# A change to a kernel

A Trainium2 kernel in Tile for eight cores. Each change is traced through the code before it is run; then its result is given, and at the end why.

## The inputs

From the reference program:

~~~python
D_MODEL = 1024
BATCH = 1
SEQ = 1024
DEPTH = 1
HEAD_DIM = 64
BLOCK_Q = 128
N_SB_HEADS = 4
DIL_PATTERNS = ((128, 1), (512, 4), (2048, 16))
N_DIL_GROUPS = len(DIL_PATTERNS)
N_DIL_HEADS = 4
N_FOX_HEADS = 4
N_DIFF_HEADS = 4
DIFF_QK_DIM = HEAD_DIM // 2
N_BRANCH = 4
BRANCH_WIDTH = 4 * HEAD_DIM
D_FF = 4 * D_MODEL
RMS_EPS = 1e-6
N_ALIBI = N_DIL_GROUPS * N_DIL_HEADS + N_DIFF_HEADS
SB_W = N_SB_HEADS * HEAD_DIM
DIL_W = N_DIL_GROUPS * N_DIL_HEADS * HEAD_DIM
FOX_W = N_FOX_HEADS * HEAD_DIM
DIFF_QK_W = N_DIFF_HEADS * 2 * DIFF_QK_DIM
DIFF_V_W = N_DIFF_HEADS * HEAD_DIM
GATE_W = N_BRANCH * D_MODEL
SPLIT_SIZES = (SB_W,) * 3 + (DIL_W,) * 3 + (FOX_W,) * 3 + (N_FOX_HEADS,) + (DIFF_QK_W, DIFF_QK_W, DIFF_V_W) + (GATE_W,)
D_IN = sum(SPLIT_SIZES)
SPLIT_OFFSETS = tuple(sum(SPLIT_SIZES[:i + 1]) for i in range(len(SPLIT_SIZES) - 1))
kernel_name = 'hybrid_gated_four_mixer_decoder'
_drawn_inputs = setup_float32
def setup_float32(seed: int = 0) -> dict:
    key = jax.random.key(0)
    ks = jax.random.split(key, 16)
    nrm = lambda k, shape, scale: jax.random.normal(k, shape, jnp.float32) * scale
    return {
        'x': nrm(ks[0], (BATCH, SEQ, D_MODEL), 1.0),
        'mix_norm_g': 1.0 + nrm(ks[1], (DEPTH, D_MODEL), 0.05),
        'w_in': nrm(ks[2], (DEPTH, D_MODEL, D_IN), D_MODEL ** -0.5),
        'b_forget': jax.random.uniform(ks[3], (DEPTH, N_FOX_HEADS), jnp.float32, 1.0, 4.0),
        'lambda_q1': nrm(ks[4], (DEPTH, DIFF_QK_DIM), 0.1),
        'lambda_k1': nrm(ks[5], (DEPTH, DIFF_QK_DIM), 0.1),
        'lambda_q2': nrm(ks[6], (DEPTH, DIFF_QK_DIM), 0.1),
        'lambda_k2': nrm(ks[7], (DEPTH, DIFF_QK_DIM), 0.1),
        'diff_norm_g': 1.0 + nrm(ks[8], (DEPTH, HEAD_DIM), 0.05),
        'w_branch': nrm(ks[9], (DEPTH, N_BRANCH, BRANCH_WIDTH, D_MODEL), BRANCH_WIDTH ** -0.5),
        'w_out': nrm(ks[10], (DEPTH, D_MODEL, D_MODEL), D_MODEL ** -0.5),
        'mlp_norm_g': 1.0 + nrm(ks[11], (DEPTH, D_MODEL), 0.05),
        'w_up': nrm(ks[12], (DEPTH, D_MODEL, D_FF), D_MODEL ** -0.5),
        'w_down': nrm(ks[13], (DEPTH, D_FF, D_MODEL), D_FF ** -0.5),
        'final_norm_g': 1.0 + nrm(ks[14], (D_MODEL,), 0.05),
    }
def setup_float32(seed=0):
    import zlib
    import numpy as np
    out = dict(_drawn_inputs(seed))
    spreads = {}
    factors = {'lambda_k1': 3.351, 'lambda_q2': 6.506, 'lambda_k2': 6.227, 'diff_norm_g': 2.957}
    for name, (base, spread) in spreads.items():
        noise = np.random.default_rng([zlib.crc32(name.encode()), seed]).standard_normal(out[name].shape)
        drawn = base * np.exp(spread * noise) if base else spread * noise
        out[name] = __import__('jax').numpy.asarray(drawn.astype(out[name].dtype))
    for name, factor in factors.items():
        out[name] = (out[name] * factor).astype(out[name].dtype)
    return out
def setup_inputs():
    return {k: jnp.asarray(v).astype(jnp.bfloat16) for k, v in setup_float32(0).items()}
~~~

## The kernel

This version passes the check below. Parts that the changes do not touch are left out, as marked.

~~~python
import numpy as np
import ml_dtypes
from concourse import mybir, bass
from concourse.replica_groups import get_dma_mask_from_physical, logical_to_physical_core_id
from concourse.libnrt import PhysicalAddress
AF = mybir.ActivationFunctionType
AL = mybir.AluOpType
AX = mybir.AxisListType
BF = mybir.dt.bfloat16
F32 = mybir.dt.float32
NEG = -1.0e30
KB = 1024
MASKS = ["Z0", "Z1", "Z2", "SC0", "Z3", "Z4", "Z5", "SC1", "TC0", "TC1", "ST0", "ST1", "SN0", "SN1",
         "D0S", "D0S_", "D0S__", "D0T", "D0T_", "D0T__", "D1Sp", "D1Sd", "D1Td", "D1Tp", "D2T", "D2S",
         "UGE", "UOX", "UXO", "MONE"]
MI = {n: i for i, n in enumerate(MASKS)}
def _bf(a):
    return np.asarray(a, dtype=np.float32).astype(ml_dtypes.bfloat16)
def _masks():
    out = np.zeros((2, 128, len(MASKS), 128), np.float32)
    a = np.arange(128)
    row, col = a[:, None], a[None, :]
    for r in range(2):
        def put(n, v):
            out[r, :, MI[n], :] = v
        def neg(ok):
            return np.where(ok, 0.0, NEG)
# ... lines 28 to 55 left out
def _pieces(v):
    v = np.asarray(v, np.float64)
    hi = v.astype(ml_dtypes.bfloat16).astype(np.float64)
    mid = (v - hi).astype(ml_dtypes.bfloat16).astype(np.float64)
    lo = (v - hi - mid).astype(ml_dtypes.bfloat16).astype(np.float64)
    return [hi, mid, lo]
# ... lines 62 to 85 left out
def _f32c():
    out = np.zeros((128, 132), np.float32)
    out[:, 0:128] = np.eye(128)
    out[0:4, 128:132] = np.triu(np.ones((4, 4)), 1)
    return out
def input_shard_spec():
    return {}
def kernel(tc, ins, outs):
    nc = tc.nc
    pe, act, dve, pool, sp = nc.tensor, nc.scalar, nc.vector, nc.gpsimd, nc.sync
    ET = mybir.EngineType
    GROUP = [list(range(8))]
# ... lines 98 to 105 left out
    DS = 32 ** -0.5
    with tc.sbuf_pool(name="cst", bufs=1) as cp, tc.sbuf_pool(name="main", bufs=1) as mp, \
            tc.psum_pool(name="ps", bufs=1) as pp:
        def bank(shape, dt=F32, name="T", tag="T"):
            return pp.tile(shape, dt, name=name, tag=tag, bufs={"T": 3, "O": 2, "gp": 1, "S": 2}[tag])
        def mt(shape, dt, name, off, bufs=1, tag=None):
            return mp.tile(shape, dt, name=name, tag=tag or name, bufs=bufs, offset=int(off * KB))
        xt = mt([128, 4, 1024], BF, "xt", 0)
        idt = cp.tile([128, 128], BF, name="idt")
        ident = idt[:]
        gT = cp.tile([128, 8], BF, name="gT")
        W = mt([128, 8, 14, 64], BF, "W", 16)
        WV = mt([128, 8, 257], BF, "WV", 30)
        WG = mt([128, 8, 768], BF, "WG", 42.25)
# ... lines 120 to 125 left out
        def xload(j):
            sp.dma_start(out=xt[:, j, :], in_=xv[bass.ds(pr, 1), j].rearrange("o i d -> (o i) d"))
        for j in range(2):
            xload(j)
        def wcol(dst, base):
            sp.dma_start(out=dst, in_=w_in[:, :, bass.ds(ph * 64 + base, 64)])
        for s, base in enumerate((512, 2304, 3584, 4356)):
            wcol(WV[:, :, s * 64:(s + 1) * 64], base)
# ... lines 134 to 139 left out
        QA = mt([128, 5, 512], BF, "QA", 74.25)
        SBQ = mt([64, 512], BF, "SBQ", 80.25)
        KA = mt([128, 8, 512], BF, "KA", 66.25)
        SBK = mt([64, 2, 512], BF, "SBK", 81.25)
        mk = cp.tile([128, len(MASKS), 128], BF, name="mk")
        def M(n, w=1):
            return mk[:, MI[n]:MI[n] + w, :].rearrange("p m c -> p (m c)")
# ... lines 147 to 156 left out
        bfg = cp.tile([128, 1], BF, name="bfg")
        sp.dma_start(out=bfg[:], in_=ins["b_forget"][0:1, bass.ds(ph, 1)].broadcast_to([128, 1]))
        fc = cp.tile([128, 132], F32, name="fc")
        sp.dma_start(out=fc[:], in_=c_f[:, :])
        identf, upper = fc[:, 0:128], fc[0:4, 128:132]
        ab = cp.tile([4, 2], F32, name="ab")
        sp.dma_start(out=ab[:], in_=c_ab[bass.ds(pr, 1)].rearrange("a o c -> (a o) c").broadcast_to([4, 2]))
        zero = cp.tile([128, 512], BF, name="zero")
        man = tc.manual_schedule(engines={ET.PE, ET.Activation, ET.DVE, ET.Pool, ET.SP})
        man.__enter__()
        pool.memset(zero[:], 0.0)
        def spin(n):
            for m in range(n):
                pe.matmul(bank([128, 512], name="spin", tag=("O", "gp")[m % 2])[:], lhsT=zero[:, 0:128], rhs=zero[:], start=True, stop=True)
        spin(14)
        mhalf = cp.tile([128, 8], F32, name="mhalf")
        pool.memset(mhalf[:], -0.5)
        warm = cp.tile([128, 1], F32, name="warm")
        act.activation(warm[:], mhalf[:, 0:1], AF.Square)
        Vt = mt([128, 8, 4, 66], BF, "Vt", 83.25)
        pool.memset(Vt[:], 1.0)
        V12 = mt([128, 2, 4, 66], BF, "V12", 87.5)
        pool.memset(V12[:], 1.0)
        pool.memset(mk[:, 0:3], 0.0)
        pool.memset(mk[:, 4:7], 0.0)
        hT = mt([128, 8, 512], BF, "hT", 34.25)
        gF = cp.tile([128, 8], F32, name="gF")
        dve.tensor_copy(gF[:], gT[:])
        ss = cp.tile([128, 4], F32, name="ss")
        rs = cp.tile([128, 4], F32, name="rs")
        fl = cp.tile([128, 8], F32, name="fl")
        def square(t):
            sq = mt([128, 1024], BF, "sq", 120.75, bufs=2)
            act.activation(sq[:], xt[:, t, :], AF.Square, accum_out=ss[:, t:t + 1])
        def stat(t):
            dve.tensor_scalar(ss[:, t:t + 1], ss[:, t:t + 1], 1.0 / 1024, 1e-6, AL.mult, AL.add)
            pool.tensor_tensor(rs[:, t:t + 1], ss[:, t:t + 1], mhalf[:, 0:1], AL.pow)
        def scale(t):
            dve.tensor_scalar(xt[:, t, :], xt[:, t, :], rs[:, t:t + 1], None, AL.mult)
            ta = bank([128, 5, 128], BF, name="ta")
            tb = bank([128, 3, 128], BF, name="tb", tag="S")
            for k in range(8):
                pe.transpose(ta[:, k, :] if k < 5 else tb[:, k - 5, :], xt[:, t, k * 128:(k + 1) * 128], ident)
            return ta, tb
        def evac(t, tp):
            c = slice(t * 128, (t + 1) * 128)
            dve.tensor_tensor(hT[:, 0:5, c], tp[0][:], gT[:, 0:5].unsqueeze(2).broadcast_to([128, 5, 128]), AL.mult)
            for k in range(5, 8):
                act.activation(hT[:, k, c], tp[1][:, k - 5, :], AF.Copy, scale=gF[:, k:k + 1])
        def vproj(t):
            pv = bank([128, 257], name="pv", tag="O")
            for k in range(8):
                pe.matmul(pv[:], lhsT=hT[:, k, t * 128:(t + 1) * 128], rhs=WV[:, k, :],
                          start=k == 0, stop=k == 7)
            act.activation(Vt[:, t, :, 0:64], pv[:, 0:256].rearrange("p (m c) -> p m c", c=64), AF.Copy)
            act.activation(fl[:, t:t + 1], pv[:, 256:257], AF.Copy)
        tps = {}
        def khalf(ps, t0):
            c = slice(t0 * 128, t0 * 128 + 256)
            for k in range(8):
                pe.matmul(ps[:, c], lhsT=W[:, k, 2:4, :].rearrange("p s c -> p (s c)"), rhs=hT[:, k, c],
                          start=k == 0 and t0 == 0, stop=k == 7, skip_group_check=True)
# ... lines 219 to 241 left out
        def proj(slots, tag="T"):
            ps = bank([128, 512], name="pj", tag=tag)
            for k in range(8):
                pe.matmul(ps[:], lhsT=W[:, k, 2 * slots:2 * slots + 2, :].rearrange("p s c -> p (s c)"), rhs=hT[:, k, :],
                          start=k == 0, stop=k == 7)
            return ps
        def perm(ap, c):
            return ap.rearrange("p (m c) -> p c m", c=c)
        SBKf = SBK[:].rearrange("p a c -> p (a c)")
        KF = KA[:].rearrange("p s c -> p (s c)")
        spt = mt([128, 8, 512], BF, "spt", 88.75)
        def zstep(S):
            j0 = S % 4
            w = 512 - 128 * j0
            z = bank([128, 512], name="z", tag="O")
            pe.matmul(z[:, 0:w], lhsT=SBKf[:, S * 128:(S + 1) * 128], rhs=SBQ[:, j0 * 128:512], start=True, stop=True)
            s = spt[:, S, 0:w]
            act.activation(s, z[:, 0:w], AF.Softplus)
            pool.tensor_tensor(s[:, 0:128], s[:, 0:128], M(f"ST{S // 4}"), AL.mult)
        ps = kps
        act.activation(SBK[:, 0, :], ps[0:64, :], AF.Copy)
        act.activation(KA[0:64, 0, :], ps[64:128, :], AF.Copy)
        ps = proj(3, "S")
# ... lines 265 to 269 left out
        with tc.collective(replica_groups=GROUP, shared_outs=[m[0] for m in moves], sems=1, stream="pair") as cc:
            for arm in tc.SwitchCoreId([ET.Pool], n=512):
                peer = logical_to_physical_core_id(arm.logical ^ 1, arm.node_id_4)
                pa = PhysicalAddress.from_phys(peer, node_id=arm.node_id_4)
                mask = get_dma_mask_from_physical(int(arm) % 128, peer)
                for dst, src in moves:
                    cc.remote_dma(dst, src, remote_sem=cc.sems[0], pid=pa.pnc, routing_id=pa.rid, dma_engine_mask=mask)
            cc.wait_inc(cc.sems[0], 16 * len(moves), acquire=[m[0] for m in moves])
        pool.memset(WG[0:1, 0, 0:1], 0.0)
        sp.dma_start(out=WG[:], in_=w_in[:, :, bass.ds(ph * 1024 + 4612, 768)])
        sp.dma_start(out=WG2[:], in_=w_in[:, :, bass.ds(ph * 1024 + 5380, 256)])
        lamv = cp.tile([128, 4, 32], BF, name="lamv")
        for n, nm_ in enumerate(("lambda_q1", "lambda_k1", "lambda_q2", "lambda_k2")):
            sp.dma_start(out=lamv[:, n, :], in_=ins[nm_][0:1, :].broadcast_to([128, 32]))
        dg = cp.tile([128, 64], BF, name="dg")
        sp.dma_start(out=dg[:], in_=ins["diff_norm_g"][0:1, :].broadcast_to([128, 64]))
        g2T = cp.tile([128, 8], BF, name="g2T")
        sp.dma_start(out=g2T[:], in_=ins["mlp_norm_g"][0].rearrange("(k p) -> p k", p=128))
        xl = cp.tile([128, 1024], BF, name="xl")
        sp.dma_start(out=xl[:], in_=ins["x"][0, bass.ds(pid * 128, 128), :])
        nm = cp.tile([128, 6, 4], BF, name="nm")
        nmp = cp.tile([128, 3, 2, 2], BF, name="nmp")
        junk = cp.tile([128, 512], BF, name="junk")
        tm = cp.tile([128, 12], F32, name="tm")
        MZ = M("Z0", 8).rearrange("p (o c) -> p o c", o=2)
        def masked_max(out, scores, mask, init=3.0e38):
            n = [int(v) for v in scores.shape[1:]]
            jk = junk[:, 0:int(np.prod(n))]
            if len(n) == 2:
                jk = jk.rearrange("p (a b) -> p a b", a=n[0])
            dve.tensor_tensor_reduce(jk, scores, mask, -1.0, init, AL.add, AL.min, out)
        def maxrow(slot, tag="T"):
            mr = bank([1, 512], name="mr", tag=tag)
            for j in range(4):
                pe.matmul(mr[0:1, j * 128:(j + 1) * 128], lhsT=nm[:, slot, j:j + 1], rhs=ident, start=True, stop=True)
            return mr
        def smax_diff():
            for j in range(4):
                w = (j + 1) * 128
                m = MZ[:, :, 512 - w:512]
                for part in range(1 if j < 2 else 2):
# ... lines 311 to 318 left out
                    for c in range(2):
# ... lines 320 to 324 left out
                        else:
                            masked_max(q_, tiles[c][:, 0:w], m[:, 1], t_)
                    yield
        def setmax_diff():
            mrs = [maxrow(1), maxrow(2)]
            act.activation(QA[32:33, 4, :], mrs[0][0:1, :], AF.Copy)
            dve.tensor_copy(QA[96:97, 4, :], mrs[1][0:1, :])
        ps = proj(0)
        act.activation(SBQ[:], ps[0:64, :], AF.Copy, scale=0.125)
        act.activation(QA[0:64, 0, :], ps[64:128, :], AF.Copy, scale=0.125)
        ps = proj(2)
# ... lines 336 to 340 left out
        ps = proj(4)
# ... lines 342 to 347 left out
        nbf = cp.tile([128, 1], F32, name="nbf")
        pool.tensor_scalar(nbf[:], bfg[:], -1.0, None, AL.mult)
        fsp = cp.tile([128, 8], F32, name="fsp")
        act.activation(fsp[:], fl[:], AF.Softplus, scale=-1.0, bias=nbf[:])
        ps = proj(5)
        dve.tensor_copy(KA[0:64, 4, :].rearrange("p (c m) -> p c m", c=2), perm(ps[0:64, :], 2))
        act.activation(KA[0:64, 5, :].rearrange("p (c m) -> p c m", c=8), perm(ps[64:128, :], 8), AF.Copy)
        next(sdiff)
        zstep(4)
        zstep(5)
        next(sdiff)
        ftp = bank([4, 2, 128], F32, name="ftp", tag="gp")
        for o in range(2):
            pe.matmul(ftp[:, o, :], lhsT=fsp[:, 4 * o:4 * o + 4], rhs=identf, start=True, stop=True)
        fo = cp.tile([4, 2, 128], F32, name="fo")
        fg = cp.tile([4, 128], F32, name="fg")
        fcum = cp.tile([4, 128], F32, name="fcum")
        fone = cp.tile([4, 128], F32, name="fone")
        pool.memset(fone[:], 1.0)
        dve.tensor_copy(fo[:], ftp[:])
        pool.tensor_tensor(fg[:], fo[:, 0, :], fo[:, 1, :], AL.add)
        dve.tensor_tensor_scan(fcum[:], fone[:], fg[:], 0.0, AL.mult, AL.add)
        ps = proj(6)
        VT = mt([128, 512], BF, "VT", 96.75)
        act.activation(VT[0:64, :].rearrange("p (c m) -> p c m", c=2), perm(ps[0:64, :], 2), AF.Copy)
        act.activation(VT[64:128, :].rearrange("p (c m) -> p c m", c=8), perm(ps[64:128, :], 8), AF.Copy)
        next(sdiff)
        zstep(6)
        zstep(7)
        warm = cp.tile([1, 1], F32, name="warm")
        act.activation(warm[:], fone[0:1, 0:1], AF.Exp)
        off2 = (None, 0, 384, 640)
        foff = cp.tile([4, 1], F32, name="foff")
        cn = cp.tile([4, 2, 128], F32, name="cn")
        pc = cp.tile([4, 3, 2, 128], BF, name="pc")
        def cumulate():
            fof = bank([4, 1], name="fof")
            pe.matmul(fof[:], lhsT=upper, rhs=fcum[:, 127:128], start=True, stop=True)
            dve.tensor_copy(foff[:], fof[:])
            dve.tensor_scalar(fcum[:], fcum[:], foff[:], None, AL.add)
            for o in range(2):
                dve.scalar_tensor_tensor(cn[:, o, :], fo[:, 1 - o, :], ab[:, o:o + 1], fcum[:], AL.mult, AL.add)
            yield
            for n in range(3):
                pool.tensor_copy(pc[:, n], cn[:])
                if n < 2:
                    pool.tensor_tensor(cn[:], cn[:], pc[:, n], AL.subtract)
                for o in range(2):
                    sp.dma_start(out=KA[65 + n:66 + n, 2 * o, :].rearrange("p (j c) -> p j c", c=128), in_=pc[:, n, o, :])
                yield
        wo = mt([128, 8, 1024], BF, "wo", 126.75)
        wov = ins["w_out"][0].rearrange("(k p) d -> p k d", p=128)
        sp.dma_start(out=wo[:, 0:4], in_=wov[:, 0:4])
        mrow = cp.tile([1, 512], F32, name="mrow")
        Y = mt([128, 4, 4, 64], BF, "Y", 118.75)
        rec = cp.tile([128, 4, 4], F32, name="rec")
        G = mt([128, 8, 6, 64], BF, "G", 102.75)
        def smax_dense(slot, ks):
            for j in range(4):
                w = (j + 1) * 128
                m = MZ[:, :, 512 - w:512]
                S = None
                for o in range(2):
                    if S is None or j >= 2:
                        S, c = bank([128, 512], name="S", tag="S"), 0
                    k0 = (ks + 2 * o) * 512
                    pe.matmul(S[:, c:c + w], lhsT=QA[0:71, slot, j * 128:(j + 1) * 128], rhs=KF[0:71, k0:k0 + w],
                              start=c == 0, stop=o == 1 or j >= 2, skip_group_check=True)
                    c += w
                    if j < 2:
                        if o == 1:
                            masked_max(nm[:, slot, j:j + 1], S[:, 0:c].rearrange("p (o c) -> p o c", o=2), m)
                    elif o == 0:
                        masked_max(tm[:, 8 + j:9 + j], S[:, 0:w], m[:, 0])
                    else:
                        masked_max(nm[:, slot, j:j + 1], S[:, 0:w], m[:, 1], tm[:, 8 + j:9 + j])
                    if j >= 2 or o == 1:
                        yield
        def setmax(slot):
            mr = maxrow(slot)
            act.activation(QA[64:65, slot, :], mr[0:1, :], AF.Copy)
        def smax_dil():
            for j in range(4):
                S = bank([128, 512], name="S", tag="S")
                f0 = 0 if j else 64
                view = S[:, 0:384].rearrange("p (o c) -> p o c", o=2)[:, :, f0:192]
                keys = KA[0:71, 1:4:2, :][:, :, max(0, 128 * j - 64):128 * j + 128]
                mask = M("D0S", 3).rearrange("p (o c) -> p o c", o=2)[:, :, f0:192]
                pe.matmul(view, lhsT=QA[0:71, 1, j * 128:(j + 1) * 128], rhs=keys, start=True, stop=False,
                          skip_group_check=True)
                pe.matmul(S[:, 384:512], lhsT=QA[0:71, 3, j * 128:(j + 1) * 128],
                          rhs=KA[0:71, 5, j * 128:(j + 1) * 128], start=False, stop=True, skip_group_check=True)
                masked_max(nm[:, 3, j:j + 1], view, mask)
                masked_max(nm[:, 5, j:j + 1], S[:, 384:512], M("D2S"))
                yield
                c, b = j // 2, j % 2
                w = (b + 1) * 128
                S = bank([128, 512], name="S", tag="S")
                pe.matmul(S[:, 0:w], lhsT=QA[0:71, 2, j * 128:(j + 1) * 128],
                          rhs=KA[0:71, 4, c * 256:c * 256 + w], start=True, stop=True)
                masked_max(nm[:, 4, j:j + 1], S[:, 0:w], M("D1Sp", 2)[:, 256 - w:256])
                yield
        def setmax_dil():
            m0, m1, m2 = maxrow(3), maxrow(4, "S"), maxrow(5, "S")
            act.activation(mrow[:], m0[0:1, :], AF.Copy)
            dve.tensor_tensor(mrow[:].rearrange("o (m c) -> o m c", c=2), mrow[:].rearrange("o (m c) -> o m c", c=2),
                              m1[0:1, :].rearrange("o (c m) -> o m c", c=2), AL.min)
            dve.tensor_tensor(mrow[:].rearrange("o (m c) -> o m c", c=8), mrow[:].rearrange("o (m c) -> o m c", c=8),
                              m2[0:1, :].rearrange("o (c m) -> o m c", c=8), AL.min)
            dve.tensor_copy(QA[64:65, 1, :], mrow[:])
            act.activation(QA[64:65, 2, :].rearrange("o (c m) -> o c m", c=2), perm(mrow[:], 2), AF.Copy)
            dve.tensor_copy(QA[64:65, 3, :].rearrange("o (c m) -> o c m", c=8), perm(mrow[:], 8))
        def newP():
            return mt([128, 512], BF, "PT", 96.75, bufs=6)
        def pv_dense(O, P, S, mix, n):
            j0 = S % 4
            for j in range(j0, 4):
                pe.matmul(O[:, j, 0:n], lhsT=P[:, (j - j0) * 128:(j - j0 + 1) * 128], rhs=Vt[:, S, mix, 0:n],
                          start=S == 0 and j == j0, stop=False, skip_group_check=True)
        pend = []
        def drain(n):
            while len(pend) > n:
                pend.pop(0)()
        def pipelined(order, score, value, done=None, lag=3):
            for S in order:
                P = score(S)
                pend.append(lambda S=S, P=P: value(S, P))
                if S == order[-1] and done is not None:
                    pend.append(done)
                drain(lag)
                yield
        def attn_dense(slot, ks, mix, O, done):
            def score(S):
                j0 = S % 4
                w = 512 - 128 * j0
                T = bank([128, 512])
                pe.matmul(T[:, 0:w], lhsT=KA[0:71, ks + 2 * (S // 4), j0 * 128:(j0 + 1) * 128],
                          rhs=QA[0:71, slot, j0 * 128:512], start=True, stop=False)
                pe.matmul(T[:, 0:128], lhsT=ident, rhs=M(f"TC{S // 4}"), start=False, stop=True)
                P = newP()
                act.activation(P[:, 0:w], T[:, 0:w], AF.Exp)
                return P
            return pipelined(range(8), score, lambda S, P: pv_dense(O(), P, S, mix, 65), done)
        def attn_diff(Os, done):
            def score(S):
                j0 = S % 4
                w = 512 - 128 * j0
                Ts = [bank([128, 512]) for c in range(2)]
                for c in range(2):
                    rows = slice(64 * c, 64 * c + 36)
                    pe.matmul(Ts[c][:, 0:w], lhsT=KA[rows, 6 + S // 4, j0 * 128:(j0 + 1) * 128],
                              rhs=QA[rows, 4, j0 * 128:512], start=True, stop=False)
                Ps = []
                for c in range(2):
                    pe.matmul(Ts[c][:, 0:128], lhsT=ident, rhs=M(f"TC{S // 4}"), start=False, stop=True)
                    P = newP()
                    act.activation(P[:, 0:w], Ts[c][:, 0:w], AF.Exp)
                    Ps.append(P)
                return Ps
            def value(S, Ps):
                for c in range(2):
                    pv_dense(Os[c](), Ps[c], S, 3, 65)
            return pipelined(range(8), score, value, done, 2)
        def attn_sb(O, done):
            def score(S):
                j0 = S % 4
                w = 512 - 128 * j0
                T = bank([128, 512])
                pe.matmul(T[:, 0:w], lhsT=SBKf[:, S * 128:(S + 1) * 128], rhs=SBQ[:, j0 * 128:512], start=True, stop=False)
                pe.matmul(T[:, 0:128], lhsT=ident, rhs=M(f"SN{S // 4}"), start=False, stop=False)
                o = S // 4
                for o2 in range(2):
                    tri = "UGE" if o2 == o else "UXO" if o == 0 else "UOX"
                    pe.matmul(T[:, 0:w], lhsT=M(tri), rhs=spt[:, 4 * o2 + j0, 0:w], start=False, stop=j0 == 3 and o2 == 1)
                if j0 < 3:
                    pe.matmul(T[:, 128:w], lhsT=M("MONE"), rhs=sp2[:, off2[j0 + 1]:off2[j0 + 1] + w - 128],
                              start=False, stop=True)
                P = newP()
                act.activation(P[:, 0:w], T[:, 0:w], AF.Exp)
                return P
            return pipelined((0, 4, 1, 5, 2, 6, 3, 7), score, lambda S, P: pv_dense(O(), P, S, 0, 64), done)
        def attn_dil(OD, done):
            def score0(S):
                j0, o = S % 4, S // 4
                w = 192 if j0 < 3 else 128
                T = bank([128, 512], tag="ST"[S % 2])
                pe.matmul(T[:, 0:w], lhsT=KA[0:71, 1 + 2 * o, j0 * 128:(j0 + 1) * 128],
                          rhs=QA[0:71, 1, j0 * 128:j0 * 128 + w], start=True, stop=True)
                dve.tensor_tensor(T[:, 0:w], T[:, 0:w], M("D0T", 3)[:, o * 192:o * 192 + w], AL.add)
                P = newP()
                act.activation(P[:, 0:w], T[:, 0:w], AF.Exp)
                return P
            def score1(b):
                w = 256 if b % 2 == 0 else 128
                T = bank([128, 512], tag="ST"[b % 2])
                pe.matmul(T[:, 0:w], lhsT=KA[0:71, 4, b * 128:(b + 1) * 128], rhs=QA[0:71, 2, b * 128:b * 128 + w],
                          start=True, stop=False, skip_group_check=True)
                pe.matmul(T[:, 256:384], lhsT=KA[0:71, 5, b * 128:(b + 1) * 128], rhs=QA[0:71, 3, b * 128:(b + 1) * 128],
                          start=False, stop=True, skip_group_check=True)
                P = newP()
                dst, src, cap = P[:, 0:384], T[:, 0:384], M("D1Td", 3)
                if w == 128:
                    dst, src = (v[:, 0:512].rearrange("p (a c) -> p a c", a=2)[:, :, 0:128] for v in (P, T))
                    cap = mk[:, MI["D1Td"]:MI["D1Td"] + 3:2, :]
                dve.tensor_tensor(src, src, cap, AL.add)
                act.activation(dst, src, AF.Exp)
                return P
            def value(s, P):
                D = OD()
                if s < 8:
                    j0 = s % 4
                    w = 192 if j0 < 3 else 128
                    pe.matmul(D[0:65, j0 * 128:j0 * 128 + w], lhsT=Vt[:, s, 1, 0:65], rhs=P[:, 0:w],
                              start=s == 0, stop=False, skip_group_check=True)
                    return
                b = s - 8
                c, mb = b // 2, b % 2
                w = 256 if mb == 0 else 128
                od1 = D[0:65, :].rearrange("v (m c) -> v c m", c=2)
                od2 = D[0:65, :].rearrange("v (m c) -> v c m", c=8)
                pe.matmul(od1[:, c, mb * 128:mb * 128 + w], lhsT=V12[:, 0, b, 0:65], rhs=P[:, 0:w],
                          start=False, stop=False, skip_group_check=True)
                pe.matmul(od2[:, 2 * b:2 * b + 2, :], lhsT=V12[:, 1, b, 0:65], rhs=P[:, 256:384],
                          start=False, stop=b == 3, skip_group_check=True)
            return pipelined(range(12), lambda s: score0(s) if s < 8 else score1(s - 8), value, done)
        def gates():
            for d in range(6):
                gp = bank([128, 512], name="gate", tag="O" if d in (1, 5) else "gp")
                for k in range(8):
                    pe.matmul(gp[:], lhsT=WG[:, k, d * 128:(d + 1) * 128], rhs=hT[:, k, :], start=k == 0, stop=k == 7)
                    if k == 7:
                        act.activation(G[:, :, d, :], gp[:].rearrange("p (s i) -> p s i", s=8), AF.Tanh, scale=0.5)
                    if k % 2 == 1:
                        yield
        gate = gates()
        class Lazy:
            def __init__(self, shape, name, tag="O"):
                self.a, self.t = (shape, name, tag), None
            def __call__(self):
                if self.t is None:
                    self.t = bank(self.a[0], name=self.a[1], tag=self.a[2])
                return self.t
        def fill(n):
            for _ in range(n):
                next(gate, None)
        def run(main, sides, fills):
            for n, _ in enumerate(main):
                for side in sides:
                    next(side, None)
                fill(int(fills[n]))
            for side in sides:
                for _ in side:
                    pass
        def bc(ap):
            return ap.unsqueeze(2).broadcast_to([128, 4, 64])
        def smax_then_set(slot, ks):
            yield
            yield from smax_dense(slot, ks)
            setmax(slot)
            yield
        cum = cumulate()
        fill(1)
        next(cum)
        next(sdiff)
        next(cum)
        fill(1)
        next(sdiff)
        fill(3)
        for _ in cum:
            pass
        sp2 = mt([128, 768], BF, "sp2", 108.75)
        for j in range(1, 4):
            w = 512 - 128 * j
            pool.tensor_tensor(sp2[:, off2[j]:off2[j] + w], spt[:, j, 0:w], spt[:, 4 + j, 0:w], AL.add)
        for j in (2, 1):
            nxt = sp2[:, off2[j + 1]:off2[j + 1] + 384 - 128 * j]
            dst = sp2[:, off2[j] + 128:off2[j] + 512 - 128 * j]
            pool.tensor_tensor(dst, dst, nxt, AL.add)
        sp.dma_start(out=wo[:, 4:8], in_=wov[:, 4:8])
        wbr = mt([128, 2, 4, 1024], BF, "wbr", 142.75)
        wbv = ins["w_branch"][0].rearrange("(t u) (h c) d -> u c t h d", t=2, h=4)
        for u in range(2):
            for t in range(2):
                sp.dma_start(out=wbr[u * 64:(u + 1) * 64, t], in_=wbv[u, :, t])
        g3 = cp.tile([128, 1024], BF, name="g3")
        sp.dma_start(out=g3[:], in_=ins["final_norm_g"].rearrange("(o d) -> o d", o=1).broadcast_to([128, 1024]))
        wupv = ins["w_up"][0].rearrange("(k p) (f c) -> f p k c", p=128, c=512)
        wdnv = ins["w_down"][0].rearrange("(f q p) d -> f p q d", p=128, q=4)
        wup, wdn = [None] * 8, [None] * 8
        for f, off in ((5, 158.75), (6, 166.75), (0, 0), (1, 8), (2, 16), (3, 24), (4, 58.25)):
            wup[f] = mt([128, 8, 512], BF, f"wup{f}", off)
            sp.dma_start(out=wup[f][:], in_=wupv[f])
        vtp = bank([128, 4, 128], BF, name="vtp")
        for b in range(4):
            pe.transpose(vtp[:, b, :], VT[:, b * 128:(b + 1) * 128], ident)
        fill(3)
        setmax_diff()
        act.activation(V12[:, 0, :, 0:64], vtp[:, :, 0:64], AF.Copy)
        act.activation(V12[:, 1, :, 0:64], vtp[:, :, 64:128], AF.Copy)
        fill(2)
        lp = cp.tile([128, 2, 32], F32, name="lp")
        pool.tensor_tensor(lp[:], lamv[:, 0:4:2, :], lamv[:, 1:4:2, :], AL.mult)
        ls = cp.tile([128, 2], F32, name="ls")
        dve.tensor_reduce(ls[:], lp[:], AX.X, AL.add)
        le = cp.tile([128, 2], F32, name="le")
        act.activation(le[:], ls[:], AF.Exp)
        nlam = cp.tile([128, 1], F32, name="nlam")
        pool.tensor_tensor(nlam[:], le[:, 1:2], le[:, 0:1], AL.subtract)
        pool.tensor_scalar(nlam[:], nlam[:], -0.2, None, AL.add)
        dg8 = cp.tile([128, 64], F32, name="dg8")
        pool.tensor_scalar(dg8[:], dg[:], 0.8, None, AL.mult)
        df = cp.tile([128, 4, 64], F32, name="df")
        df2 = cp.tile([128, 4, 64], F32, name="df2")
        dss = cp.tile([128, 4], F32, name="dss")
        O1 = Lazy([128, 4, 66], "O1")
        O2 = Lazy([128, 4, 66], "O2")
        OF = Lazy([128, 4, 66], "OF")
        OD = Lazy([66, 512], "OD", "gp")
        OS = Lazy([128, 4, 66], "OS")
        def done1():
            dve.reciprocal(rec[:, 0, :], O1()[:, :, 64])
            dve.tensor_tensor(df[:], O1()[:, :, 0:64], bc(rec[:, 0, :]), AL.mult)
        def done2():
            dve.reciprocal(rec[:, 1, :], O2()[:, :, 64])
            dve.tensor_scalar(rec[:, 1, :], rec[:, 1, :], nlam[:], None, AL.mult)
            dve.tensor_tensor(df2[:], O2()[:, :, 0:64], bc(rec[:, 1, :]), AL.mult)
        def diff_tail():
            dve.tensor_tensor(df[:], df[:], df2[:], AL.add)
            yield
            pool.tensor_tensor(df2[:], df[:], df[:], AL.mult)
            yield
            dve.tensor_reduce(dss[:], df2[:], AX.X, AL.add)
            dve.tensor_scalar(dss[:], dss[:], 1.0 / 64, 1e-6, AL.mult, AL.add)
            pool.tensor_tensor(dss[:], dss[:], mhalf[:, 0:4], AL.pow)
            yield
            dve.tensor_tensor(df[:], df[:], bc(dss[:]), AL.mult)
            yield
            dve.tensor_tensor(Y[:, :, 3, :], df[:], dg8[:].unsqueeze(1).broadcast_to([128, 4, 64]), AL.mult)
        def donef():
            dve.reciprocal(rec[:, 3, :], OF()[:, :, 64])
            dve.tensor_tensor(Y[:, :, 2, :], OF()[:, :, 0:64], bc(rec[:, 3, :]), AL.mult)
        odS = mt([65, 512], F32, "odS", 120.75)
        def doned():
            dve.tensor_copy(odS[:], OD()[0:65, :])
        def done12():
            done1()
            done2()
        run(attn_diff([O1, O2], done12), [smax_then_set(0, 0)], "11111111")
        run(attn_dense(0, 0, 2, OF, donef), [smax_dil()], "11111100")
        fill(24)
        GR = mt([128, 8, 6, 64], BF, "GR", 110.75)
        with tc.collective(replica_groups=GROUP, shared_outs=[GR[:]], sems=1, stream="gate") as cc:
            inc = cc.remote_dma_broadcast_einops(GR[:], G[:], remote_sem=cc.sems[0], rearrange="R p S d i -> S p R d i")
            cc.wait_inc(cc.sems[0], inc, acquire=[GR[:]])
        G2 = mt([128, 8, 2, 64], BF, "G2", 42.25)
        GR2 = mt([128, 8, 2, 64], BF, "GR2", 116.75)
        def last_gates():
            for d in range(2):
                gp = bank([128, 512], name="gate", tag=("O", "T")[d])
                for k in range(8):
                    pe.matmul(gp[:], lhsT=WG2[:, k, d * 128:(d + 1) * 128], rhs=hT[:, k, :], start=k == 0, stop=k == 7)
                    if k == 7:
                        act.activation(G2[:, :, d, :], gp[:].rearrange("p (s i) -> p s i", s=8), AF.Tanh, scale=0.5)
                    if k % 2 == 1:
                        yield
        last = last_gates()
        yp = {}
        ysT = mt([128, 8, 2, 64], BF, "ysT", 122.75)
        def ytrans(t):
            yp[t] = bank([128, 512], BF, name="yp", tag="S")
            for j in range(4):
                pe.transpose(yp[t][:, j * 128:(j + 1) * 128], Y[:, j, 2 * t:2 * t + 2, :].rearrange("p u c -> p (u c)"), ident)
            dve.tensor_copy(ysT[:, :, t, :], yp[t][:].rearrange("p (s i) -> p s i", s=8))
        sb, dil, dtail = attn_sb(OS, None), attn_dil(OD, doned), diff_tail()
        next(sb)
        setmax_dil()
        for c in "sgddgsddgsddgsddsdddds":
            next({"s": sb, "d": dil, "g": last}[c])
            if c == "s":
                next(dtail, None)
        next(sb)
        drain(2)
        ytrans(1)
        next(last)
        ot = bank([128, 4, 66], name="ot", tag="gp")
        for j in range(4):
            pe.transpose(ot[:, j, 0:65], odS[:, j * 128:(j + 1) * 128], identf[0:65, 0:65])
        dve.reciprocal(rec[:, 2, :], ot[:, :, 64])
        dve.tensor_tensor(Y[:, :, 1, :], ot[:, :, 0:64], bc(rec[:, 2, :]), AL.mult)
        drain(0)
        act.activation(Y[:, :, 0, :], OS()[:, :, 0:64], AF.Copy)
        next(last)
        ytrans(0)
        yr = mt([128, 2, 8, 64], BF, "yr", 124.75)
        with tc.collective(replica_groups=GROUP, shared_outs=[yr[:]], sems=1) as cc:
            inc = cc.remote_dma_broadcast_einops(yr[:], ysT[:], remote_sem=cc.sems[0], rearrange="R p S t i -> S p t R i")
            cc.wait_inc(cc.sems[0], inc, acquire=[yr[:]])
        for _ in last:
            pass
        spin(2)
        with tc.collective(replica_groups=GROUP, shared_outs=[GR2[:]], sems=1, stream="gate") as cc:
            inc = cc.remote_dma_broadcast_einops(GR2[:], G2[:], remote_sem=cc.sems[0], rearrange="R p S d i -> S p R d i")
            cc.wait_inc(cc.sems[0], inc, acquire=[GR2[:]])
        wup[7] = mt([128, 8, 512], BF, "wup7", 34.25)
        for f, off in ((0, 42.25), (1, 88.75), (2, 50.25), (3, 66.25), (4, 74.25), (5, 142.75), (6, 150.75), (7, 126.75)):
            wdn[f] = mt([128, 4, 1024], BF, f"wdn{f}", off)
            sp.dma_start(out=wdn[f][:], in_=wdnv[f])
            if f == 0:
                sp.dma_start(out=wup[7][:], in_=wupv[7])
        mT = [bank([128, 4, 128], name="mT", tag="S") for _ in range(2)]
        mS = mt([128, 8, 128], BF, "mS", 122.75)
        def branch(t, d0, nd, outs_):
            for d in range(nd):
                for h in range(4):
                    for u in range(2):
                        c = (d0 + d) * 128
                        o, first = outs_[u]
                        pe.matmul(o[:, :, d, :], lhsT=wbr[u * 64:(u + 1) * 64, t, h, c:c + 128],
                                  rhs=yr[u * 64:(u + 1) * 64, t, 2 * h:2 * h + 2, :],
                                  start=first and h == 0 and d == 0, stop=h == 3, skip_group_check=True)
        def gating(gate_, o, nd):
            gb = mt([128, 2, nd * 64], BF, f"gb{nd}", 96.75 if nd == 4 else 100.75, bufs=4)
            dve.scalar_tensor_tensor(gb[:], gate_.rearrange("p r d i -> p r (d i)"), 1.0,
                                     o.rearrange("p r d i -> p r (d i)"), AL.add, AL.mult)
            return gb
        def fold(n, d0, nd, gb, first):
            half, dd = d0 // 4, d0 % 4
            for r in range(2):
                pe.matmul(mT[half][:, dd:dd + nd, r:128:2], lhsT=ident, rhs=gb[:, r],
                          start=first and r == 0, stop=n == 3, skip_group_check=True)
            if n == 3:
                for e in range(0, nd, 2):
                    act.activation(mS[:, d0 + e:d0 + e + 2, :], mT[half][:, dd + e:dd + e + 2, :], AF.Copy, scale=0.5)
        bA = [bank([128, 2, 4, 64], name="bp", tag="O" if n == 3 else "T") for n in range(4)]
        bB = [bank([128, 2, 2, 2, 64], name="bq", tag=("gp", "O")[u]) for u in range(2)]
        branch(0, 0, 4, [(bA[0], True), (bA[1], True)])
        gA = [gating(GR[:, 2 * n:2 * n + 2, 0:4, :], bA[n][:], 4) for n in range(2)]
        branch(1, 0, 4, [(bA[2], True), (bA[3], True)])
        gA += [gating(GR[:, 2 * n:2 * n + 2, 0:4, :], bA[n][:], 4) for n in range(2, 4)]
        for t in range(2):
            branch(t, 4, 2, [(bB[u][:, t], t == 0) for u in range(2)])
        bC = [bank([128, 2, 2, 2, 64], name="bq", tag="T") for u in range(2)]
        for t in range(2):
            branch(t, 6, 2, [(bC[u][:, t], t == 0) for u in range(2)])
        gB = [gating(GR[:, 2 * n:2 * n + 2, 4:6, :], bB[n % 2][:, n // 2], 2) for n in range(4)]
        for n in range(4):
            fold(n, 0, 4, gA[n], n == 0)
        for n in range(4):
            fold(n, 4, 2, gB[n], n == 0)
        gC = [gating(GR2[:, 2 * n:2 * n + 2, :, :], bC[n % 2][:, n // 2], 2) for n in range(4)]
        xo = [bank([128, 512], name="xo", tag=tg) for tg in ("T", "O")]
        def wout(half, ks):
            for k in ks:
                pe.matmul(xo[half][:], lhsT=mS[:, k, :], rhs=wo[:, k, half * 512:(half + 1) * 512],
                          start=k == 0, stop=k == 7)
        x1b = mt([128, 1024], BF, "x1b", 118.75)
        x1 = mt([128, 1024], F32, "x1", 110.75)
        h2T = mt([128, 8, 128], BF, "h2T", 120.75)
        st = cp.tile([128, 8], F32, name="st")
        scr = mt([128, 1024], BF, "scr", 100.75)
        def resid(half):
            c = slice(half * 512, half * 512 + 512)
            dve.tensor_tensor(x1b[:, c], xo[half][:], xl[:, c], AL.add)
        hps = {}
        def flip(half):
            hps[half] = hp = bank([128, 4, 128], BF, name="hp", tag=("gp", "S")[half])
            for k in range(4):
                pe.transpose(hp[:, k, :], x1b[:, (half * 4 + k) * 128:(half * 4 + k + 1) * 128], ident)
        def h2(half):
            k4 = slice(half * 4, half * 4 + 4)
            dve.tensor_tensor(h2T[:, k4, :], hps[half][:], g2T[:, k4].unsqueeze(2).broadcast_to([128, 4, 128]), AL.mult)
        ups = {}
        def up(f, ks):
            if f not in ups:
                ups[f] = bank([128, 4, 128], name="ups")
            for q in range(4):
                for k in ks:
                    pe.matmul(ups[f][:, q, :], lhsT=wup[f][:, k, q * 128:(q + 1) * 128], rhs=h2T[:, k, :],
                              start=k == 0 and q == 0, stop=k == 7 and q == 3, skip_group_check=True)
# ... lines 827 to 841 left out
        for half in range(2):
            c = slice(half * 512, half * 512 + 512)
            dve.tensor_tensor(x1[:, c], xo[half][:], xl[:, c], AL.add)
            act.activation(scr[:, c], x1[:, c], AF.Square, accum_out=st[:, half:half + 1])
        dve.tensor_tensor(st[:, 2:3], st[:, 0:1], st[:, 1:2], AL.add)
        dve.tensor_scalar(st[:, 2:3], st[:, 2:3], 1.0 / 1024, 1e-6, AL.mult, AL.add)
        dve.reciprocal(st[:, 3:4], st[:, 2:3])
        aT = mt([128, 8, 4, 128], BF, "aT", 102.75)
# ... lines 850 to 856 left out
        of = mt([128, 1024], BF, "of", 118.75, tag="x1b")
        og = mt([128, 8, 1024], BF, "og", 0)
        rso = cp.tile([128, 1], F32, name="rso")
        rsg = cp.tile([128, 8], F32, name="rsg")
        def down(n):
            c = chunks[n]
            for f in range(8):
                for q in range(4):
                    pe.matmul(dn[n][:], lhsT=aT[:, f, q, :], rhs=wdn[f][:, q, c],
                              start=f == 0 and q == 0, stop=f == 7 and q == 3)
            dve.scalar_tensor_tensor(x1[:, c], dn[n][:], st[:, 3:4], x1[:, c], AL.mult, AL.add)
            if n < 3:
                act.activation(scr[:, c], x1[:, c], AF.Square, accum_out=st[:, 4 + n:5 + n])
            else:
                dve.tensor_tensor_reduce(scr[:, c], x1[:, c], x1[:, c], 1.0 / 1024, st[:, 1:2], AL.mult, AL.add, st[:, 2:3])
            dve.tensor_tensor(of[:, c], x1[:, c], g3[:, c], AL.mult)
        with tc.collective(replica_groups=GROUP, shared_outs=[og[:], rsg[:]], sems=5) as cc:
            def arms():
                for arm in tc.SwitchCoreId([ET.Pool], n=512):
                    rank = arm.logical % 8
                    root = logical_to_physical_core_id(arm.logical - rank, arm.node_id_4)
                    pa = PhysicalAddress.from_phys(root, node_id=arm.node_id_4)
                    yield arm, rank, root, dict(pid=pa.pnc, routing_id=pa.rid,
                                                dma_engine_mask=get_dma_mask_from_physical(int(arm) % 128, root))
            for n in range(3):
                down(n)
            for arm, rank, root, to in arms():
                for n in range(3):
                    cc.remote_dma(og[:, rank, chunks[n]], of[:, chunks[n]], remote_sem=cc.sems[n], **to)
            dve.tensor_reduce(st[:, 0:1], st[:, 4:7], AX.X, AL.add)
            dve.tensor_scalar(st[:, 1:2], st[:, 0:1], 1.0 / 1024, 1e-6, AL.mult, AL.add)
            down(3)
            pool.tensor_tensor(rso[:], st[:, 2:3], mhalf[:, 0:1], AL.pow)
            for arm, rank, root, to in arms():
                cc.remote_dma(og[:, rank, chunks[3]], of[:, chunks[3]], remote_sem=cc.sems[3], **to)
# ... lines 892 to 908 left out
~~~

## The check

Each version is built for the chip and then run in the instruction-level simulator with its race detector on. The run must end, and the outputs must be finite and agree with the reference within bounds. A version can fail by a data race, a semaphore race, a deadlock, NaN or inf, wrong values, a read of memory that it has not written, or a refusal by the build. The simulator fills memory that was never written with NaN and refuses most reads of bytes that still belong to an earlier tile. Tile gives a tile its slot at its first write; tiles of one tag take their slots in the order in which the code first writes them, while other ready work may be reordered; a deadlock over slots is found when the kernel is built.

## Change 1, to the kernel above

~~~diff
--- before.py
+++ after.py
@@ -447,6 +447,8 @@
                           rhs=KA[0:71, 4, c * 256:c * 256 + w], start=True, stop=True)
                 masked_max(nm[:, 4, j:j + 1], S[:, 0:w], M("D1Sp", 2)[:, 256 - w:256])
                 yield
+            setmax_dil()
+            yield
         def setmax_dil():
             m0, m1, m2 = maxrow(3), maxrow(4, "S"), maxrow(5, "S")
             act.activation(mrow[:], m0[0:1, :], AF.Copy)
@@ -615,14 +617,6 @@
         fill(3)
         for _ in cum:
             pass
-        sp2 = mt([128, 768], BF, "sp2", 108.75)
-        for j in range(1, 4):
-            w = 512 - 128 * j
-            pool.tensor_tensor(sp2[:, off2[j]:off2[j] + w], spt[:, j, 0:w], spt[:, 4 + j, 0:w], AL.add)
-        for j in (2, 1):
-            nxt = sp2[:, off2[j + 1]:off2[j + 1] + 384 - 128 * j]
-            dst = sp2[:, off2[j] + 128:off2[j] + 512 - 128 * j]
-            pool.tensor_tensor(dst, dst, nxt, AL.add)
         sp.dma_start(out=wo[:, 4:8], in_=wov[:, 4:8])
         wbr = mt([128, 2, 4, 1024], BF, "wbr", 142.75)
         wbv = ins["w_branch"][0].rearrange("(t u) (h c) d -> u c t h d", t=2, h=4)
@@ -656,6 +650,14 @@
         pool.tensor_scalar(nlam[:], nlam[:], -0.2, None, AL.add)
         dg8 = cp.tile([128, 64], F32, name="dg8")
         pool.tensor_scalar(dg8[:], dg[:], 0.8, None, AL.mult)
+        sp2 = mt([128, 768], BF, "sp2", 108.75)
+        for j in range(1, 4):
+            w = 512 - 128 * j
+            pool.tensor_tensor(sp2[:, off2[j]:off2[j] + w], spt[:, j, 0:w], spt[:, 4 + j, 0:w], AL.add)
+        for j in (2, 1):
+            nxt = sp2[:, off2[j + 1]:off2[j + 1] + 384 - 128 * j]
+            dst = sp2[:, off2[j] + 128:off2[j] + 512 - 128 * j]
+            pool.tensor_tensor(dst, dst, nxt, AL.add)
         df = cp.tile([128, 4, 64], F32, name="df")
         df2 = cp.tile([128, 4, 64], F32, name="df2")
         dss = cp.tile([128, 4], F32, name="dss")
@@ -693,7 +695,8 @@
             done1()
             done2()
         run(attn_diff([O1, O2], done12), [smax_then_set(0, 0)], "11111111")
-        run(attn_dense(0, 0, 2, OF, donef), [smax_dil()], "11111100")
+        sdil = smax_dil()
+        run(attn_dense(0, 0, 2, OF, donef), [sdil, sdil], "11111100")
         fill(24)
         GR = mt([128, 8, 6, 64], BF, "GR", 110.75)
         with tc.collective(replica_groups=GROUP, shared_outs=[GR[:]], sems=1, stream="gate") as cc:
@@ -720,8 +723,7 @@
             dve.tensor_copy(ysT[:, :, t, :], yp[t][:].rearrange("p (s i) -> p s i", s=8))
         sb, dil, dtail = attn_sb(OS, None), attn_dil(OD, doned), diff_tail()
         next(sb)
-        setmax_dil()
-        for c in "sgddgsddgsddgsddsdddds":
+        for c in "sddgsddgsddgsddgsddsdd":
             next({"s": sb, "d": dil, "g": last}[c])
             if c == "s":
                 next(dtail, None)
~~~

### Trace

1. Hunks in order.
 - `smax_dil` gains `setmax_dil()` and a ninth yield. This touches `nm` slots 3–5, one "T" and two "S" banks, `mrow`, and `QA[64:65, 1..3, :]`.
 - The `sp2` block (six Pool adds, offset 108.75, 1.5 KiB) moves below `dg8`.
 - `run(attn_dense...)` receives `[sdil, sdil]`, one generator listed twice.
 - The direct `setmax_dil()` goes, and the order string becomes `"sddgsddgsddgsddgsddsdd"`. This touches `pend`, the O/gp/S/T tags, `OD`, `odS`, `ot`, `OS` and the `last` gates.

2. Is `setmax_dil` callable inside `smax_dil`? Its `def` runs before the generator body is first advanced, so the name is bound.
 Trips: main step n=0 advances `sdil` twice (j=0), n=3 reaches yield 8, and n=4 runs `setmax_dil` and yield 9. The next call returns None through `next(side, None)`.
 All eight masked maxima are therefore traced before `maxrow(3)`, and every `smax_dil` matmul reading QA slots 1–3 precedes the overwrite of row 64. `attn_dense` reads slot 0, so it is unaffected.

3. Can the banks of `setmax_dil` jam at n=4? `m0` needs the T slot of score 2, freed by that score's earlier Exp. `m1` and `m2` need the two S slots of j=3, freed by the earlier `masked_max` on DVE. Nothing later is needed, so this closes.

4. Does the later `sp2` still come before its readers? Its first reader is `rhs=sp2[:, off2[j0 + 1]...` in `attn_sb`, traced after both runs. `spt` at 88.75–96.75 is not rewritten before the move; `wdn[1]` at 88.75 comes after. `sp2` spans 108.75–110.25, between G's end (102.75+6) and GR at 110.75. The source operands are SBUF bf16, legal for Pool. Closed.

5. String counts. Old: six s, twelve d, four g. New: `sdd g` four times gives four s, eight d, four g; then `sdd sdd` gives two s, four d. The totals match, so `sb` makes 1+6+1 = 8 trips and `dil` 12.

6. O slots with the first g now later. `pend` starts as [V6, V7, donef]. The first `next(sb)` pops V6, s pops V7, d0 pops donef, and d1 pops sb's first value, so OS takes an O slot before the gate does. The gate then needs the other slot: gate d=5 was freed by its Tanh and OF by `donef`, both traced before. Four g's finish `last` d=0, as before. No jam here.

7. What is left in `pend` at the end? The lag is 3, and `done` is appended with d11.
 Old tail `dddds`, then `next(sb)`: after d11 [d10, d11, doned]; s gives [d11, doned, s]; `next(sb)` gives [doned, s, s7]; `drain(2)` pops `doned`. So `odS` was written just before `ot`.
 New tail `sdd`, then `next(sb)`: after d10 [d9, s, d10] at most. d11 appends d11 and doned, making five, and pops two: [d10, d11, doned]. `next(sb)` appends s7 and pops d10: [d11, doned, s7]. `drain(2)` pops d11 and leaves [doned, s7].
 `doned` is therefore not traced until `drain(0)`.

8. What stands between? `ot = bank([128, 4, 66], name="ot", tag="gp")`, then `pe.transpose(ot[:, j, 0:65], odS[:, ...])`, then `dve.reciprocal(rec[:, 2, :], ot[:, :, 64])` and the Y multiply, and only then `drain(0)` with `dve.tensor_copy(odS[:], OD()[0:65, :])`. The transposes read `odS` before its sole write.

9. Could the slot hide this? Tag "gp" has one slot, and OD holds it from value d0. OD's last accessor is the copy in `doned`, so `ot`'s first write on PE must wait for that copy. The copy is on DVE behind `dve.reciprocal` of `ot` in the manual order, and the Trainium skill gives VectorE as strict FIFO. The reciprocal waits for the transposes, and the transposes wait for OD's release: PE → DVE copy → DVE reciprocal → PE is a cycle. It contains no timing choice.

10. Remaining places. `ytrans(1)` reads Y mixes 2 and 3. `diff_tail` has five segments and is advanced at each of six s, so Y[..,3,..] is complete. `ytrans(0)` follows `drain(0)`. Those are sound.

11. Weighing. Two faults share one cause: `odS` is read before its only write, and the single "gp" slot is asked for while OD still awaits a reader queued behind `ot`'s own reader. The slot cycle is certain on every schedule and is met while the kernel is built, before any simulated read of `odS`. The forecast is a deadlock over the gp slot, with the unwritten read as the lesser alternative.

Verdict before the run: it deadlocks (chance of passing: 3 in 100).

### Result

The version deadlocked.

~~~text
concourse.bass_interp.DeadlockException: Deadlock detected!
Tile wdn0_4256 (needed by I-4257, InstDMACopy from kernel.py::756) is waiting for a slot of tag 'wdn0' (without tag= or offset=, a tile's tag is its name) of pool 'main' (bufs=1); live tiles on the bytes of that tag's free slots: G2_4021.
Tile ot_4218 (needed by I-4219, InstMatmult from kernel.py::736) is waiting for a slot of tag 'gp' of pool 'ps' (bufs=1); all of that tag's slots are held by OD_4082.
If the tiles on a line above must be live at the same time, raise bufs= for their tag or give some of them another tag.
If tiles on the same bytes must be live at the same time, give one of them other bytes, for example with offset= or a larger ring window.
Core 0, ins I-4220, InstMatmult from kernel.py::736 deadlocked waiting for instruction I-4219, InstMatmult from kernel.py::736 to start in instruction I-4220
Core 0, ins I-4221, InstMatmult from kernel.py::736 deadlocked waiting for instruction I-4219, InstMatmult from kernel.py::736 to start in instruction I-4221
Core 0, ins I-4223, InstReciprocal from kernel.py::737 deadlocked waiting for instruction I-4220, InstMatmult from kernel.py::736 to complete in instruction I-4223
Core 0, ins I-4223, InstReciprocal from kernel.py::737 deadlocked waiting for instruction I-4222, InstMatmult from kernel.py::736 to complete in instruction I-4223
Core 0, ins I-4223, InstReciprocal from kernel.py::737 deadlocked waiting for instruction I-4221, InstMatmult 
~~~

## Trying a fix

Steps 7 to 9 found it. `ot_4218` waits for tag 'gp', held by `OD_4082`, whose last reader in `doned` stays pended until `drain(0)`, behind reciprocal I-4223. The `wdn0`/`G2_4021` line follows from the stall. `doned` must be popped before `ot`, with only the last sb value left.

~~~diff
--- before.py
+++ after.py
@@ -729,5 +729,5 @@
                 next(dtail, None)
         next(sb)
-        drain(2)
+        drain(1)
         ytrans(1)
         next(last)
~~~

After the last `next(sb)` the list is [d11, doned, s7]. `drain(1)` pops d11 and `doned`, so `odS` is written and OD released before `ot`; s7 waits for `drain(0)` as before. The new string keeps its counts. OS and the gate find free O slots, at most four values hold the six PT slots, and `sp2` keeps free bytes. No new tile or wait appears, so a hidden second fault is the main risk, and a small one. Chance of passing: 91 in 100.

The patched version passed the check.

The run confirms that popping `doned` before `ot` ends the deadlock, though the patched version was not run on a chip. The patch cures the fault and keeps every part of the change. It traces `doned` ahead of `ytrans(1)`; d11's value was already popped there by `drain(2)`. By the code, `drain(1)` just before `ot` would also serve, but that was not run. The moved `sp2` block was not tested alone.

## Why change 1 failed

The deciding rule is in the code and the message: tag "gp" has one slot, and that slot's release must not be queued behind a reader of its next tile. Before the change the order string ended in s. That entry and s7 followed `doned` in `pend`, so `drain(2)` reached `doned` before `ot` was traced. With the twelfth d last, only s7 follows it, and a drain to two entries is one too shallow.

On a chip. The build stops while the instructions are being ordered, so no program exists and nothing reaches a chip.

The trace in hindsight. The forecast was right. Steps 7 to 9 decided it, and the runs bear them out.

Two counts in the trace are false, though the verdict does not rest on them. Step 1 gives the `sp2` block six Pool adds, but its two loops make three and two, which is five. Step 2 speaks of eight masked maxima, but `smax_dil` calls `masked_max` three times for each of four j, which is twelve; eight is the number of its old yields. All twelve are still traced before `maxrow(3)`.

The trace's second fault, the transposes reading `odS` before its only write, has the same cause. The patched version lacks it, since `drain(1)` pops `doned` before `ot`. Its pass also agrees with the closed doubts on the moved `sp2`, on `setmax_dil` inside `smax_dil`, and on the O slots with the first g later, since all three remain in that version, though none was tested alone. No verdict rested on left-out lines.

To carry over. When the order of trips in a lagged pipeline is changed, recount the pending list entry by entry to the drain that must run the final callback. Check that this callback frees a single-slot tag before the next tile of that tag is used.
